# A change to a kernel

A Trainium2 kernel in raw Bass. Each change is traced through the code before it is run; then its result is given, and at the end why.

## The inputs

From the reference program:

~~~python
D_MODEL = 1024
BATCH = 1
SEQ = 1024
DEPTH = 1
DEC_BATCH = 8
DEC_SEQ = 16
PAST_LEN = 256
CHUNK = 64
Q_BLOCK = 128
RET_HEADS = 8
RET_HD = 64
FOX_HEADS = 8
FOX_HD = 64
D_RET = RET_HEADS * RET_HD
D_FOX = FOX_HEADS * FOX_HD
D_MIX = D_RET + D_FOX
IN_COLS = 4 * D_RET + 3 * D_FOX + FOX_HEADS
SPLITS = [D_RET, 2 * D_RET, 3 * D_RET, 4 * D_RET, 4 * D_RET + D_FOX, 4 * D_RET + 2 * D_FOX, 4 * D_RET + 3 * D_FOX]
ROPE_BASE = 10000.0
N_KEYS = 128
N_EXPERTS = N_KEYS * N_KEYS
PEER_HEADS = 8
PEER_DKEY = 256
PEER_HALF = PEER_DKEY // 2
PEER_TOPK = 16
PEER_BLOCK = 128
EPS = 1e-6
kernel_name = 'retention_fox_peer_streaming_step'
F32 = jnp.float32
_drawn_inputs = setup_inputs
def setup_inputs(seed: int = 0) -> dict:
    key = jax.random.key(seed)
    ks = jax.random.split(key, 20)
    nrm = jax.random.normal
    return {
        'x_prompt': nrm(ks[0], (BATCH, SEQ, D_MODEL), F32),
        'x_sample': nrm(ks[1], (DEC_BATCH, DEC_SEQ, D_MODEL), F32),
        'cache_fox_k': nrm(ks[2], (DEPTH, DEC_BATCH, PAST_LEN, FOX_HEADS, FOX_HD), F32),
        'cache_fox_v': nrm(ks[3], (DEPTH, DEC_BATCH, PAST_LEN, FOX_HEADS, FOX_HD), F32),
        'cache_fox_logf': jax.nn.log_sigmoid(2.0 + nrm(ks[4], (DEPTH, DEC_BATCH, PAST_LEN, FOX_HEADS), F32)),
        'state_ret': 0.5 * nrm(ks[5], (DEPTH, DEC_BATCH, RET_HEADS, RET_HD, RET_HD), F32),
        'norm1_g': 1.0 + 0.02 * nrm(ks[6], (DEPTH, D_MODEL), F32),
        'w_in': nrm(ks[7], (DEPTH, D_MODEL, IN_COLS), F32) * (D_MODEL ** -0.5),
        'b_f': 2.0 + 0.5 * nrm(ks[8], (DEPTH, FOX_HEADS), F32),
        'fox_qn_g': 1.0 + 0.02 * nrm(ks[9], (DEPTH, FOX_HEADS, FOX_HD), F32),
        'fox_kn_g': 1.0 + 0.02 * nrm(ks[10], (DEPTH, FOX_HEADS, FOX_HD), F32),
        'ret_out_g': 1.0 + 0.02 * nrm(ks[11], (DEPTH, RET_HEADS, RET_HD), F32),
        'fox_out_g': 1.0 + 0.02 * nrm(ks[12], (DEPTH, FOX_HEADS, FOX_HD), F32),
        'w_out': nrm(ks[13], (DEPTH, D_MIX, D_MODEL), F32) * (D_MIX ** -0.5),
        'norm2_g': 1.0 + 0.02 * nrm(ks[14], (DEPTH, D_MODEL), F32),
        'peer_wq': nrm(ks[15], (DEPTH, D_MODEL, PEER_HEADS * PEER_DKEY), F32) * (D_MODEL ** -0.5),
        'peer_keys': nrm(ks[16], (DEPTH, 2, PEER_HEADS, N_KEYS, PEER_HALF), F32) * (PEER_HALF ** -0.5),
        'peer_u': nrm(ks[17], (DEPTH, N_EXPERTS, D_MODEL), F32) * (D_MODEL ** -0.5),
        'peer_v': nrm(ks[18], (DEPTH, N_EXPERTS, D_MODEL), F32) * (PEER_HEADS ** -0.5),
    }
def setup_inputs(seed=0):
    import zlib
    import numpy as np
    out = dict(_drawn_inputs(seed))
    spreads = {}
    factors = {'fox_qn_g': 3.387,
     'fox_kn_g': 2.723,
     'ret_out_g': 12.222,
     'fox_out_g': 7.645,
     'norm2_g': 7.889}
    for name, (base, spread) in spreads.items():
        noise = np.random.default_rng([zlib.crc32(name.encode()), seed]).standard_normal(out[name].shape)
        drawn = base * np.exp(spread * noise) if base else spread * noise
        out[name] = __import__('jax').numpy.asarray(drawn.astype(out[name].dtype))
    for name, factor in factors.items():
        out[name] = (out[name] * factor).astype(out[name].dtype)
    return out
~~~

## The kernel

This version passes the check below. Parts that the changes do not touch are left out, as marked.

~~~python
import math
import numpy as np
import concourse.bass as bass
from concourse import mybir
from contextlib import ExitStack
F32 = mybir.dt.float32
BF16 = mybir.dt.bfloat16
U32 = mybir.dt.uint32
I32 = mybir.dt.int32
ALU = mybir.AluOpType
ACT = mybir.ActivationFunctionType
AX = mybir.AxisListType
P = 128
D = 1024
KC = D // P
NP_TOK, NB, NS, PAST = 1024, 8, 16, 256
TILES = (NP_TOK + NB * NS) // P
PT = NP_TOK // P
ST = PT
NH, HD = 8, 64
GW = NH * HD
# ... lines 22 to 26 left out
def emit(nc, a):
    ctx = ExitStack()
    with ctx:
        def sb(name, shape, dt=F32):
# ... lines 31 to 33 left out
        M = flat("M", 51488)
# ... lines 35 to 45 left out
        ident = sb("ident", [P, P])
# ... lines 47 to 55 left out
        dec = sb("dec", [P, 2, 2, NH])
# ... lines 57 to 61 left out
        grow = spare[:, GW:GW + D]
# ... lines 63 to 67 left out
        small = sb("small", [P, 64])
# ... lines 69 to 82 left out
                def sem(name):
                    used.append(nc.alloc_semaphore(f"{name}_{len(phases)}"))
                    return used[-1]
# ... lines 86 to 90 left out
        def phase_norm(block, sem, ps):
# ... lines 92 to 98 left out
            xt = Rreg[:, quarter:quarter + TILES * D].rearrange("p (s d) -> p s d", s=TILES)
# ... lines 100 to 117 left out
            def _(sp):
# ... lines 119 to 121 left out
                for t in range(TILES):
                    sp.dma_start(xt[:, t, :], x_rows(t)).then_inc(x_in[t], 16)
                    if t == 0:
                        load_w(RQ, 1, wq_in)
                    if t == 1:
                        for dst, src in turns:
                            sp.dma_start(dst[tuple(slice(None) for _ in dst.shape)], src).then_inc(rot_in, 16)
                for dst, src in loads:
                    sp.dma_start(dst[tuple(slice(None) for _ in dst.shape)], src).then_inc(const_in, 16)
# ... lines 131 to 138 left out
            def _(act):
                act.dma_start(grow1, a["norm1_g"].partition_broadcast(P)
                              .rearrange("p a c -> p (a c)")).then_inc(first_in, 16)
                act.dma_start(ident[:, :], a["c_ident"]).then_inc(first_in, 16)
                def square(t):
# ... lines 144 to 146 left out
                    nc.scalar.activation(junk, xt[:, t, :], ACT.Square, accum_out=small[:, t:t + 1]).then_inc(sq_done, 1)
# ... lines 148 to 257 left out
        def projection(groups, tiles):
            def body(block, sem, ps):
# ... lines 260 to 272 left out
                if with_ff:
                    sq_done, ss_done, rs_done = sem("sq_done"), sem("ss_done"), sem("rs_done")
                    pool_step, out_done = sem("pool_step"), sem("out_done")
# ... lines 276 to 291 left out
                def _(sp):
# ... lines 293 to 304 left out
                    for n, (g, t) in enumerate(steps):
                        if with_ff and n == 6:
                            sp.wait_ge(c_done, 1)
                            sp.dma_start(a["csd"], csum0).then_inc(out_done, 16)
                            sp.wait_ge(ffT, 2)
                            sp.dma_start(a["lft"], lgfT[:, NP_TOK:]).then_inc(out_done, 16)
                            outs += 2
                        if g in (FQ, FK) and with_ff:
                            sp.wait_ge(ev_done, order[n] + 1)
                            src, dk = (qT, "qts") if g == FQ else (kT, "kts")
                            sp.dma_start(a[dk][:, :, t * P:(t + 1) * P], src[:, :, t * P:(t + 1) * P]
                                         ).then_inc(out_done, 16)
# ... lines 317 to 327 left out
                        sp.dma_start(dst, src).then_inc(out_done, 16)
                        outs += 1
                    if with_ff:
                        sp.wait_ge(ff_log, 1)
                        sp.dma_start(a["new_fox_logf_p"][0, 0].rearrange("(t p) h -> p t h", p=P),
                                     lgf[:, 0:PT, :]).then_inc(out_done, 16)
                        sp.dma_start(a["new_fox_logf_s"][0].rearrange("b n h -> (b n) h"),
                                     lgf[:, ST, :]).then_inc(out_done, 16)
                        outs += 2
                    if outs:
                        sp.wait_ge(out_done, 16 * outs)
# ... lines 339 to 341 left out
                def _(pe):
# ... lines 343 to 356 left out
                    for n, (g, t) in enumerate(steps):
# ... lines 358 to 379 left out
                        if with_ff and n == 5:
                            pe.wait_ge(ffT, 1)
                            nc.tensor.transpose(ffpt[:, 0, 0:P], lgf[:, ST, :], ident[:, :]).then_inc(ft_done, 1)
# ... lines 383 to 517 left out
        def phase_retention(block, sem, ps):
# ... lines 519 to 543 left out
            sn_done, sn_out, out_done, oTt, oTm = sem("sn_done"), sem("sn_out"), sem("out_done"), sem("oTt"), sem("oTm")
# ... lines 545 to 553 left out
            def _(sp):
# ... lines 555 to 561 left out
                for s, t in enumerate(ORDER):
                    sp.wait_ge(rg_done, s + 1)
                    sp.dma_start(a["rets"][t], mixo[:, t, 0:GW]).then_inc(out_done, 16)
                    if t in PIECE:
                        r = PIECE[t]
                        sp.wait_ge(sn_out, r + 1)
                        for par in range(2):
                            sp.dma_start(a["new_state_ret_s"][0, :, 2 * r + par].rearrange("b d e -> d b e"),
                                         sadd[64 * par:64 * par + 64, r]).then_inc(out_done, 16)
                        if r == PAIRS - 1:
                            sp.wait_ge(out_done, 16 * (s + 1 + 2 * PAIRS))
                            sp.dma_start(wbuf[:, 1], a["w_in"][0, :, FQ * GW:(FQ + 1) * GW]
                                         .rearrange("(k p) c -> p k c", p=P)).then_inc(fq_in, 16)
                    if t == PT - 1:
                        sp.wait_ge(st_done, PT)
                        for par in range(2):
                            sp.dma_start(a["new_state_ret_p"][0, 0].rearrange("(r q) d e -> q d r e", q=2)[par],
                                         st[64 * par:64 * par + 64]).then_inc(out_done, 16)
                sp.wait_ge(out_done, 16 * (TILES + 2 + 2 * PAIRS))
            @block.tensor
            def _(pe):
                def scores(t, half):
                    s = AT[t]
                    if s >= 1:
                        pe.wait_ge(mask_done, 2 * (s - 1) + half + 1)
# ... lines 587 to 653 left out
                def gate(t, k):
# ... lines 655 to 657 left out
                    if k == 0 and s == 0:
                        pe.wait_ge(wg_in, 16 * KC)
# ... lines 660 to 689 left out
                for c in range(3):
# ... lines 691 to 695 left out
                    for k in range(KC):
                        last = nc.tensor.matmul(ff_bank[c][0:NH, 0:w], ffw[:, k, :], hT[:, k, 512 * c:512 * c + w],
                                                start=(k == 0), stop=(k == KC - 1))
                    last.then_inc(ff_row, 1)
            @block.vector
            def _(dve):
# ... lines 702 to 706 left out
                def mask(t):
                    s = AT[t]
                    for half in range(2):
                        dve.wait_ge(sc_done, 2 * s + half + 1)
# ... lines 711 to 715 left out
                        nc.vector.tensor_tensor(sT[:, s % 2, half], sc[half][:, :, :],
# ... lines 717 to 727 left out
                def spread(r):
# ... lines 729 to 739 left out
                def gated(t):
# ... lines 741 to 744 left out
                    nc.vector.tensor_reduce(small[:, o:o + 8], heads(tmp[:, s % 2, :]), AX.X, ALU.add).then_inc(ss_done, 1)
# ... lines 746 to 753 left out
                    link(nc.vector.tensor_tensor(heads(mixo[:, t, 0:GW]), heads(tmp[:, 4, :]),
                                                 bc(small[:, 32 + o:40 + o].unsqueeze(2), [P, NH, HD]), ALU.mult))
                    dve.sem_inc(rg_done, 1)
                mask(0)
                for s, t in enumerate(ORDER):
# ... lines 759 to 764 left out
                    if s + 1 < TILES and ORDER[s + 1] in PIECE:
                        spread(PIECE[ORDER[s + 1]])
                    gated(t)
            @block.gpsimd
            def _(pool):
                for s in range(TILES):
                    o = 8 * (s % 2)
                    pool.wait_ge(ss_done, s + 1)
                    nc.gpsimd.tensor_scalar(small[:, 16 + o:24 + o], small[:, o:o + 8], 1.0 / HD, EPS,
                                            ALU.mult, ALU.add).then_inc(pool_step, 1)
                    pool.wait_ge(pool_step, s + 1)
                    nc.gpsimd.tensor_tensor(small[:, 32 + o:40 + o], small[:, 16 + o:24 + o], nhalf[:, :], ALU.pow
# ... lines 777 to 805 left out
                act.wait_ge(ff_cp, 3)
        NSEG = 2 * PH
# ... lines 808 to 813 stand in the diff
        FIRST = [FOX.index((g, 0, GT * g)) for g in range(GROUPS)] + [len(FOX)]
        WIDE = [sum(t >= 4 for _, _, t in FOX[:n]) for n in range(len(FOX) + 1)]
# ... lines 816 to 819 left out
        def front_steps():
            rest, choice, banks = [], [], {}
            def add(thread, name, **parts):
                thread.append((name, {e: (p[0], list(p[1:])) for e, p in parts.items()}))
# ... lines 824 to 884 left out
            def values(g, n):
                t, nt = FOX[n][2], len(tiles_of(g))
                add(rest, ("foxv", g, n),
                    pe=(0.1 + 0.33 * (t + 1), ("act", ("foxq" if t >= 4 else "foxp", g, n)),
                        *bank("D", "act", ("foxv", g, n))),
                    act=(0.4, ("pe", ("foxv", g, n))))
                done = n + 1 - FIRST[g]
                if done % (2 * nt) == 0:
                    r = done // (2 * nt) - 1
                    add(rest, ("fout", g, r), pe=(0.9, ("act", ("foxv", g, n)), *bank("C", "dve", ("fout", g, r))),
                        dve=(0.9, ("pe", ("fout", g, r))))
            for g in range(GROUPS):
# ... lines 897 to 939 left out
                def turn_back(i):
                    add(rest, ("hxt", g, i), pe=(2.6, ("dve", ("hxn", g, i)), *bank("AB", "act", ("hxt", g, i))),
                        act=(1.4, ("pe", ("hxt", g, i))),
                        sp=(32.0 if g and i == GT - 1 else 6.0, ("act", ("hxt", g, i))))
                for step in ("n0 t0 n1 m00 t1 n2 m01 m02 m03 a0 m10 t2 x0 m11 m12 b0 m13 a1 "
                             "m20 x1 m21 b1 m22 m23 a2 x2").split():
# ... lines 946 to 952 left out
                    elif kind == "m":
                        q = int(step[2])
                        c, half = divmod(q, 2)
                        held = bank("CD"[c], "dve", ("hadd", g, i)) if half == 0 else []
                        add(rest, ("hmm", g, i, q),
                            pe=(3.8, ("act", ("hturn", g, i)), ("sp", ("hload", g)), *held))
                    elif kind == "a":
                        add(rest, ("hadd", g, i), dve=(1.5, ("pe", ("hmm", g, i, 3))), act=(1.2, ("dve", ("hadd", g, i))),
                            sp=(60.0 if g else 20.0, ("dve", ("hadd", g, i)), ("pe", ("hmm", g, i, 3))))
                        add(rest, ("hpow2", g, i), pool=(1.2, ("act", ("hadd", g, i))))
                    elif kind == "x":
                        old = [("pe", ("hxt", g, i - 2))] if i >= 2 else []
# ... lines 965 to 974 left out
                def score_keys(i):
                    old = [("dve", ("rtop", g, i - 2, 4))] if i >= 2 else []
                    add(rest, ("rscore", g, i), pe=(1.4, ("act", ("rturn", g, i)), ("sp", ("hxt", g, GT - 1)),
                                                    *bank("D", "act", ("rscore", g, i))),
# ... lines 979 to 985 stand in the diff
                            add(rest, ("rload", g, i // GT), sp=(42.0, ("pe", ("rscore", g, i - 1))))
                        data = ("sp", ("hload" if g == 0 else "hadd" if b < 2 else "rload", g)
                                + (() if g == 0 else (GT - 1,) if b < 2 else (b - 1,)))
                        last = [("act", ("hxt", g, block_of(g, i)[1]))]
# ... lines 990 to 1022 left out
        def deal(threads):
# ... lines 1024 to 1028 left out
            due, done, did = {e: [[] for _ in range(count[e] + 1)] for e in engines}, {}, {e: 0 for e in engines}
            landed, dots, tanh, freed = [], [], [], []
            mbytes = {"load": 4.0, "loadq": 0.8, "pload": 3.6, "phts": 1.5, "hload": 5.7, "hadd": 0.5, "hxt": 0.5,
# ... lines 1032 to 1040 left out
            def step_start(e, th):
# ... lines 1042 to 1044 left out
                if any(d not in done for d in need):
                    return None
                return max([free[e]] + [done[d] + 0.1 for d in need])
            def work_ready(e):
# ... lines 1049 to 1051 left out
                if e == "pool":
                    moved = done.get(("act", ("rexp", i // P // GT, i // P % GT)))
                    if moved is None or i >= NR and (i - NR) // 4 >= len(freed):
                        return None
                    empty = 0.0 if i < 5 else done.get(("pe", ("rq", 0, 5 if i < 7 else 7, 1)))
                    if empty is None:
# ... lines 1058 to 1063 stand in the diff
                if e == "pe":
# ... lines 1065 to 1072 stand in the diff
            def hoped(e):
                if e not in ("act", "pe") or 4 * did[e] + 3 >= len(landed):
                    return math.inf
                return max(landed[4 * did[e] + 3] + 1.3, free["dve"]) + (0.5 if e == "act" else 1.2)
            while True:
# ... lines 1078 to 1097 left out
                if th is not None:
# ... lines 1099 to 1102 left out
                    done[(e, name)] = start + parts[e][0]
                    if e == "sp" and landed:
                        backlog += 2.4 * (mbytes[name[0]] + (4.7 if name[0] in ("hadd", "hxt") and name[2] == GT - 1 else 0.0))
# ... lines 1106 to 1127 left out
            assert all(at[e][th] == len(queue[e][th]) for e in engines for th in range(len(threads)))
            return due
# ... lines 1130 to 1136 stand in the diff
            W0 = 26112
            kTg = M[:, W0:W0 + 4096].rearrange("p (r n) -> p r n", r=PAIRS)
            vg = M[:, W0 + 4096:W0 + 8192].rearrange("p (t c) -> p t c", t=PT)
            ck = M[:, W0:W0 + 2048].rearrange("p (s j c) -> p s j c", s=2, j=2)
            cv = M[:, W0 + 2048:W0 + 4096].rearrange("p (s j c) -> p s j c", s=2, j=2)
            vnew = M[0:NS, W0 + 4096:W0 + 8192].rearrange("p (b c) -> p b c", b=NB)
            def wout(g):
                o = W0 if g else 8192
                return M[:, o:o + 8192].rearrange("p (k c) -> p k c", k=KC)
            def wq(g, b):
                o = 4096 * b if g == 0 and b < 2 else W0 + 4096 * (b % 2)
                return M[:, o:o + 4096].rearrange("p (k c) -> p k c", k=KC)
            fq = M[:, 34304:35840].rearrange("p (r n) -> p r n", r=PAIRS)
            mix = M[:, 35840:38912].rearrange("p (t c) -> p t c", t=GT)
            S0 = 38912
            S = M[:, S0:S0 + 10528]
# ... lines 1153 to 1161 left out
            ckT = M[:, 34304:35328].rearrange("p (r n) -> p r n", r=PAIRS)
            psT = M[:, 35328:35712].rearrange("p (j m) -> p j m", j=3)
# ... lines 1164 to 1166 left out
            hTl = [(M[:, 35840:38912], S[:, 0:3072])[i // 3][:, D * (i % 3):D * (i % 3 + 1)].rearrange("p (k n) -> p k n", k=KC)
                   for i in range(LATE)]
            p_out = [M[:, 34304 + GW * i:34304 + GW * (i + 1)] for i in range(2)]
            p_turn = [M[:, 35328:35840], S[:, 7944:8456]]
            p_work, p_gain = S[:, 8456:8968], [S[:, 8968 + GW * i:8968 + GW * (i + 1)] for i in range(2)]
            p_sq = [spare[:, GW + D:], S[:, 9992:10504]]
            pw = [M[:, W0 + 4096 * i:W0 + 4096 * (i + 1)].rearrange("p (k c) -> p k c", k=KC) for i in range(2)]
            mT = S[:, 0:2048].rearrange("p (s k n) -> p s k n", s=2, k=KC)
            xt = S[:, 2048:5120].rearrange("p (i d) -> p i d", i=GT)
            xn = S[:, 5120:7168].rearrange("p (s d) -> p s d", s=2)
            xT = S[:, 7456:10528].rearrange("p (i k n) -> p i k n", i=GT, k=KC)
# ... lines 1178 to 1194 left out
            oh0 = M[:, 8192:9216].rearrange("p (k j) -> p k j", j=TOPK)
            keys2 = S[:, 5904:6928].rearrange("p (s i n) -> p s i n", s=2, i=4)
            keys4 = [M[:, o:o + 1024].rearrange("p (s i n) -> p s i n", s=2, i=4) for o in (37888, 34304)]
            def keysT(g, b):
                return keys2[:, b % 2] if g else keys4[b // 2][:, b % 2]
            sq = spare[:, GW + D:]
# ... lines 1201 to 1212 left out
            EF = ps("ef", [P, 2, 512])
            yp = ps("yp", [P, D])
# ... lines 1215 to 1227 left out
            pnd, ptr, pte, pva = (sem(x) for x in ("pnd", "ptr", "pte", "pva"))
            pt_out, pk_out, pv_out = ([sem(x + "0"), sem(x + "1")] for x in ("pt_out", "pk_out", "pv_out"))
# ... lines 1230 to 1236 stand in the diff
            gate_done, moved, g_moved = sem("gate_done"), sem("moved"), sem("g_moved")
# ... lines 1238 to 1245 stand in the diff
                def load_decay(u):
                    g, h = u // NH, u % NH
# ... lines 1248 to 1259 left out
                def load_hT(part):
                    for i in range(GT * part, GT * part + GT):
                        sp.dma_start(hTl[i].rearrange("p k n -> p (k n)"), a["hts"][GT + i]).then_inc(ph_in[part], 16)
                def load_wout(g, chunks=range(KC)):
                    for k in chunks:
                        sp.dma_start(wout(g)[:, k, :], a["w_out"][0, k * P:(k + 1) * P, :]).then_inc(w_in[k], 16)
                def front(step):
                    kind, g, arg = step[0], step[1], step[2:]
                    if kind == "pload":
                        q = arg[0]
                        if q == 0:
                            sp.wait_ge(q_mm, 10)
# ... lines 1272 to 1278 stand in the diff
                                     .rearrange("(k p) c -> p k c", p=P)).then_inc(pw_in[q % 2], 16)
                        if q == 0:
# ... lines 1281 to 1322 left out
                    elif kind == "loadq":
                        t0 = GT * g
                        if g:
                            sp.wait_ge(gate_done, t0)
                            sp.dma_start(fq, a["qts"][:, :, t0 * P:(t0 + GT) * P]).then_inc(fq_in, 16)
                            sp.dma_start(mix[:, :, 0:GW], a["rets"][t0:t0 + GT].rearrange("t p c -> p t c")
# ... lines 1329 to 1363 left out
                    elif kind == "hload":
                        sp.wait_ge(ofin, 4 * g + 4)
                        for i in range(GT):
# ... lines 1367 to 1369 left out
                            sp.dma_start(xt[:, i, :], src).then_inc(x_in, 16)
# ... lines 1371 to 1375 left out
                    elif kind == "hadd":
                        t = GT * g + arg[0]
                        sp.wait_ge(x1_add, 2 * t + 2)
                        sp.dma_start(a["x1"][t], xt[:, arg[0], :]).then_inc(x1_out, 16)
# ... lines 1380 to 1384 left out
                            load_wq(g, 0)
                            load_wq(g, 1)
# ... lines 1387 to 1393 stand in the diff
                    elif kind == "rload":
                        b = arg[0] + 1
# ... lines 1396 to 1398 left out
                            sp.wait_ge(s_mm, 4 * GT * g + GT * (b - 1))
                            sp.dma_start(keysT(g, b), a["keys_t"][:, 4 * b:4 * b + 4, :]).then_inc(key_in[b], 16)
# ... lines 1401 to 1409 stand in the diff
                             .rearrange("p a c -> p (a c)")).then_inc(g2_in, 16)
                sp.dma_start(e32[:, :], a["c_e32"]).then_inc(e32_in, 16)
                for t in range(TILES):
# ... lines 1413 to 1433 stand in the diff
                sp.wait_ge(pk_out[0], 8 * LATE)
                sp.wait_ge(pk_out[1], 8 * LATE)
# ... lines 1436 to 1438 left out
            def _(pool):
                steps_done = [0]
                def rsqrt(src, dst, scale):
                    nc.gpsimd.tensor_scalar(dst, src, scale, EPS, ALU.mult, ALU.add).then_inc(pstep, 1)
                    steps_done[0] += 1
                    pool.wait_ge(pstep, steps_done[0])
                    return nc.gpsimd.tensor_tensor(dst, dst, nhalf[:, 0:dst.shape[1]], ALU.pow)
                def front(step):
# ... lines 1447 to 1461 left out
                    elif kind == "hpow":
                        i = step[2]
                        pool.wait_ge(hs_done, GT * g + i + 1)
                        rsqrt(small[:, 8 * i:8 * i + 8], small[:, 24 + 8 * i:32 + 8 * i], 1.0 / HD).then_inc(rs_done, 1)
# ... lines 1466 to 1472 stand in the diff
                        pool.wait_ge(moved, 16 * t + 4 * (s + 1))
                    if n >= NR and n % 4 == NR % 4:
# ... lines 1475 to 1486 left out
            def _(act):
# ... lines 1488 to 1519 left out
                def front(step):
# ... lines 1521 to 1549 left out
                    elif kind == "spread":
# ... lines 1551 to 1594 left out
                    elif kind == "hadd":
                        t = GT * g + arg[0]
                        act.wait_ge(x1_add, 2 * t + 2)
                        if t >= 1:
                            act.wait_ge(xsq, t)
                        nc.scalar.activation(xT[:, GT - 1].rearrange("p k n -> p (k n)"), xt[:, arg[0], :], ACT.Square,
                                             accum_out=small[:, 48 + arg[0]:49 + arg[0]]).then_inc(xsq, 1)
                    elif kind == "hxt":
                        t = GT * g + arg[0]
                        act.wait_ge(xt_mm, t + 1)
                        nc.scalar.copy(xT[:, arg[0], 0:4, :], four(half_ab[0]))
                        nc.scalar.copy(xT[:, arg[0], 4:8, :], four(half_ab[1])).then_inc(xT_ev, 1)
# ... lines 1607 to 1618 left out
                    elif kind == "rscore":
# ... lines 1620 to 1623 left out
                        if arg[0] == 0:
                            act.wait_ge(x1_out, 16 * GT * (g + 1))
# ... lines 1626 to 1638 left out
                def spread_x(t, j):
                    if t >= 1:
                        act.wait_ge(dot_done, t * P - 3 + j)
                    for half in range(2):
                        act.wait_ge(rep_mm, 8 * t + 2 * j + half + 1)
                        nc.scalar.copy(xrep[:, j, 512 * half:512 * half + 512], EF[:, half, :]).then_inc(xr_ev, 1)
# ... lines 1645 to 1660 left out
            def _(pe):
# ... lines 1662 to 1710 left out
                def front(step):
                    kind, g, arg = step[0], step[1], step[2:]
                    if kind == "pmm":
                        j, half = arg
# ... lines 1715 to 1746 left out
                    elif kind == "fout":
# ... lines 1748 to 1750 left out
                        for i in range(nt):
                            last = nc.tensor.transpose(four(C)[:, i, :], oTs[:, u % 2, i, :], ident[:, :])
                        last.then_inc(otr_mm, 1)
                    elif kind == "skeys":
                        b = arg[0]
                        if b < NB:
                            pe.wait_ge(ck_in[b % 2], 16 * (b // 2 + 1))
                            claim("AB", kt_ev, b + 1)
                            for r in range(PAIRS):
                                for j in range(2):
                                    last = nc.tensor.transpose(four(half_ab[r // 2])[:, 2 * (r % 2) + j, :],
                                                               ck[:, b % 2, j, r * P:(r + 1) * P], ident[:, :])
                            last.then_inc(kt_mm, 1)
                        if b >= 1:
                            pe.wait_ge(spn, b)
                            claim("D", so_ev, 2 * b)
                            for j in range(2):
                                nc.tensor.transpose(four(Dk)[:, j, :], pns[:, j * P:(j + 1) * P], ident[:, :])
                            nc.tensor.transpose(four(Dk)[0:NS, 2, :], pns[:, PAST:PAST + NS], ident[:, :]).then_inc(st_mm, 1)
# ... lines 1770 to 1799 left out
                    elif kind == "sback":
                        pe.wait_ge(so_ev, 2 * NB)
                        claim("A", fT_ev, 1)
                        for r in range(PAIRS):
                            last = nc.tensor.transpose(four(half_ab[0])[:, r, :], foT[:, r, :], ident[:, :])
                        last.then_inc(fT_mm, 1)
                    elif kind == "hturn":
# ... lines 1807 to 1809 left out
                        for k in range(KC):
                            last = nc.tensor.transpose(four(half_ab[k // 4])[:, k % 4, :],
                                                       mix[:, arg[0], k * P:(k + 1) * P], ident[:, :])
                        last.then_inc(t_mm, 1)
                    elif kind == "hmm":
                        t, (c, half) = GT * g + arg[0], divmod(arg[1], 2)
                        if arg[1] == 0:
                            pe.wait_ge(m_ev, t + 1)
                        if half == 0:
                            claim("CD"[c], x1_add, 2 * t + c + 1)
                        for k in range(4 * half, 4 * half + 4):
                            if arg[0] == 0 and c == 0:
                                pe.wait_ge(w_in[k], 16 * (g + 1))
                            last = nc.tensor.matmul((C, Dk)[c][:, :], mT[:, t % 2, k, :],
                                                    wout(g)[:, k, 512 * c:512 * c + 512],
                                                    start=(k == 0), stop=(k == KC - 1))
                        if half:
                            last.then_inc(y_mm, 1)
                    elif kind == "hxt":
                        t = GT * g + arg[0]
                        pe.wait_ge(xn_done, t + 1)
                        claim("AB", xT_ev, t + 1)
                        for k in range(KC):
                            last = nc.tensor.transpose(four(half_ab[k // 4])[:, k % 4, :],
                                                       xn[:, t % 2, k * P:(k + 1) * P], ident[:, :])
                        last.then_inc(xt_mm, 1)
                    elif kind == "rq":
                        i, half = 4 * GT * g + arg[0], arg[1]
                        b, tt = block_of(g, arg[0])
                        if half == 0:
                            pe.wait_ge(xT_ev, GT * g + tt + 1)
                            pe.wait_ge(wq_in[b], 16 * (g + 1))
                            claim("AB"[i % 2], q_cp, i + 1)
                        for k in range(4 * half, 4 * half + 4):
                            last = nc.tensor.matmul(half_ab[i % 2], xT[:, tt, k, :], wq(g, b)[:, k, :],
                                                    start=(k == 0), stop=(k == KC - 1))
                        if half:
                            last.then_inc(q_mm, 1)
                    elif kind == "rturn":
# ... lines 1849 to 1851 left out
                        for s in range(4):
                            last = nc.tensor.transpose(four(C)[:, s, :], qsb[:, i % 2, s * P:(s + 1) * P], ident[:, :])
                        last.then_inc(qt_mm, 1)
                    elif kind == "rscore":
# ... lines 1856 to 1859 left out
                        claim("D", sc_ev, i + 1)
# ... lines 1861 to 1863 left out
                        last.then_inc(s_mm, 1)
                def fox_bank(n):
# ... lines 1866 to 1893 stand in the diff
                        for step in due["pe"][32 * t + k]:
                            front(step)
# ... lines 1896 to 1902 left out
            def _(dve):
# ... lines 1904 to 1940 left out
                def choose(g, tt, h0, h1, oh):
# ... lines 1942 to 2000 left out
                    for half in range(2):
                        for q in range(TOPK * h0, TOPK * h1, 64):
                            o = oh
                            dl(nc.vector.tensor_tensor(o, bc(cif[:, half, q:q + 64].unsqueeze(2), [P, 64, TOPK]),
# ... lines 2005 to 2010 left out
                            dl(nc.vector.tensor_reduce(sel[:, half, q:q + 64], o, AX.X, ALU.add))
# ... lines 2012 to 2019 left out
                def front(step):
# ... lines 2021 to 2097 left out
                    elif kind == "hsum":
                        t = GT * g + arg[0]
                        dve.wait_ge(sq_done, t + 1)
                        nc.vector.tensor_reduce(small[:, 8 * arg[0]:8 * arg[0] + 8], heads(sq), AX.X, ALU.add
                                                ).then_inc(hs_done, 1)
                    elif kind == "hnorm":
# ... lines 2104 to 2107 left out
                        dl(nc.vector.tensor_tensor(heads(mix[:, i, GW:]), heads(mix[:, i, GW:]),
                                                   bc(small[:, 24 + 8 * i:32 + 8 * i].unsqueeze(2), [P, NH, HD]), ALU.mult))
                        nc.vector.tensor_tensor(mix[:, i, GW:], mix[:, i, GW:], gain_fox[:, :],
                                                ALU.mult).then_inc(mix_done, 1)
                    elif kind == "hadd":
                        t, i = GT * g + arg[0], arg[0]
                        dve.wait_ge(x_in, 16 * GT * (g + 1))
                        for c in range(2):
                            dve.wait_ge(y_mm, 2 * t + c + 1)
                            nc.vector.tensor_tensor(xt[:, i, 512 * c:512 * c + 512], (C, Dk)[c][:, :],
                                                    xt[:, i, 512 * c:512 * c + 512], ALU.add).then_inc(x1_add, 1)
                    elif kind == "hxn":
                        t, i = GT * g + arg[0], arg[0]
                        dve.wait_ge(xrs, t + 1)
                        if i == 0:
# ... lines 2123 to 2130 stand in the diff
                        i, p = arg
                        if g == 0 and i == 0:
# ... lines 2133 to 2138 left out
                    elif kind == "rgate":
# ... lines 2140 to 2142 left out
                        dl(nc.vector.reciprocal(small[:, 56:64], ssum))
                        if t >= 1:
                            dve.wait_ge(g_moved, 16 * t)
                        nc.vector.tensor_tensor(gate[:, :].rearrange("p (h n) -> p h n", h=PH), ef,
                                                bc(small[:, 56:64].unsqueeze(2), [P, PH, TOPK]), ALU.mult
                                                ).then_inc(gate_done, 1)
                def dot(t, s):
                    n = t * P + s
                    dve.wait_ge(uv_in[n % NR], 16 * (n // NR) + 16)
                    if s < 4:
                        dve.wait_ge(xr_ev, 8 * t + 2 * s + 2)
                    row = ring[n % NR][:, 0:D]
# ... lines 2155 to 2157 left out
                def weigh(t, k):
# ... lines 2159 to 2175 left out
                    nc.vector.scalar_tensor_tensor(out=strips[:, n % 2], in0=bc(g[:, 2, :].unsqueeze(2), [P, 4, 32]),
                                                   scalar=1.0, in1=exg[:, :, :], op0=ALU.add, op1=ALU.mult
# ... lines 2178 to 2185 stand in the diff
                            front(step)
                        if t == 0 and s == 0:
                            dve.wait_ge(e32_in, 16)
                        dot(t, s)
                        if s % 4 == 3:
# ... lines 2191 to 2196 stand in the diff
        program(phase_norm)
        program(projection([RK, RV], [TILES] * 3))
# ... lines 2199 to 2202 left out
def shape_constants():
# ... lines 2204 to 2214 left out
    dec = np.stack([np.exp(grown), np.exp(-grown) * HD ** -0.5])
# ... lines 2216 to 2231 left out
    return {
# ... lines 2233 to 2236 left out
        "c_dec": np.ascontiguousarray(dec.transpose(2, 0, 1, 3)).astype(f), "c_sdec": sdec.astype(f),
# ... lines 2238 to 2244 left out
_OUTS = [("y_prompt", (1, NP_TOK, D)), ("y_sample", (NB, NS, D)),
# ... lines 2246 to 2249 left out
def kernel(**inputs):
# ... lines 2251 to 2258 left out
    data["c_wff"] = np.ascontiguousarray(
        np.asarray(inputs["w_in"])[0, :, 7 * GW:].reshape(KC, P, NH).transpose(1, 0, 2))
# ... lines 2261 to 2263 left out
    for name, v in data.items():
        arrays[f"in_{name}"] = v
# ... lines 2266 to 2272 stand in the diff
    emit(nc, a)
    r = _run(nc, [arrays], core_ids=[0])
    return tuple(r.results[0][f"out_{name}"] for name, _ in _OUTS)
~~~

## The check

Each version is built for the chip and then run in the instruction-level simulator with its race detector on. The run must end, and the outputs must be finite and agree with the reference within bounds. A version can fail by a data race, a semaphore race, a deadlock, NaN or inf, wrong values, a read of memory that it has not written, or a refusal by the build. The simulator fills memory that was never written with NaN and refuses most reads of bytes that still belong to an earlier tile.

## Change 1, to the kernel above

~~~diff
--- before.py
+++ after.py
@@ -808,6 +808,7 @@
         GROUPS = 3
         GT = TILES // GROUPS
         NR = 9
+        ROW = P - 20
         def tiles_of(g):
             return [t for t in range(GT * g, GT * g + GT) if t < PT]
         FOX = [(g, h, t) for g in range(GROUPS) for h in range(NH) for t in tiles_of(g)]
@@ -979,7 +980,7 @@
                         act=(0.7, ("pe", ("rscore", g, i)), *old))
                 for i in range(n + 1):
                     if g == 0 and i == 5:
-                        add(rest, ("spread", g), pe=(5.0, ("sp", ("hxt", g, GT - 1))), act=(5.0, ("pe", ("spread", g))))
+                        add(rest, ("spread", g), dve=(1.3, ("sp", ("hxt", g, GT - 1))), pe=(5.0, ("dve", ("spread", g))), act=(5.0, ("pe", ("spread", g))))
                     if i < n:
                         b = block_of(g, i)[0]
                         if g and i % GT == 0 and 1 <= i // GT < 3:
@@ -1058,6 +1059,8 @@
                         return None
                     return max(moved, empty, freed[(i - NR) // 4] if i >= NR else 0.0)
                 if e == "dve":
+                    if i % P == ROW and i // P + 1 < TILES and ("sp", ("hadd", (i // P + 1) // GT, GT - 1)) not in done:
+                        return None
                     return None if i >= len(landed) or summing() else landed[i]
                 if e == "act":
                     return None if 4 * i + 3 >= len(dots) or spreading() else dots[4 * i + 3] + 0.5
@@ -1065,8 +1068,7 @@
                     return None if i >= len(tanh) else tanh[i] + 0.5
                 t, k = divmod(i, 3)
                 need = (P * t + 3, P * t + 3, P * t + 3)[k] if i else -1
-                stored = (("hxt", t // GT, GT - 1) if i == 0 else ("hxt", 0, 0), ("hadd", t // GT, GT - 1),
-                          ("hxt", min(t + 1, TILES - 1) // GT, GT - 1))[k]
+                stored = ("hadd", (min(t + 1, TILES - 1) if k == 2 else 0) // GT, GT - 1)
                 if need >= len(dots) or ("sp", stored) not in done:
                     return None
                 return max(done[("sp", stored)], dots[need] if need >= 0 else 0.0)
@@ -1130,7 +1132,7 @@
         def phase_tail(block, sem, ps):
             ring = [M[:, 2 * i * D:2 * (i + 1) * D] for i in (4, 5, 6, 7, 8, 0, 1, 2, 3)]
             xrep = M[:, 18432:22528].rearrange("p (j d) -> p j d", j=4)
-            xTn = M[:, 22528:23552].rearrange("p (k n) -> p k n", k=KC)
+            x1b = M[:, 22528:23552]
             xb = M[:, 23552:24576]
             idxH = M[:, 24576:25344].bitcast(I32).rearrange("p (t k j) -> p t k j", t=6, j=4)
             gateH = M[:, 25344:26112].rearrange("p (t k j) -> p t k j", t=6, j=4)
@@ -1230,7 +1232,7 @@
             w_in, g2_in = [sem(f"w_in{k}") for k in range(KC)], sem("g2_in")
             sq_done, hs_done, pstep, rs_done, mix_done = (sem(x) for x in ("sq_done", "hs_done", "pstep", "rs_done", "mix_done"))
             t_mm, m_ev, y_mm, x1_add, x1_out = (sem(x) for x in ("t_mm", "m_ev", "y_mm", "x1_add", "x1_out"))
-            xsq, xrs, xn_done, xt_mm, xT_ev, xT_out = (sem(x) for x in ("xsq", "xrs", "xn_done", "xt_mm", "xT_ev", "xT_out"))
+            xsq, xrs, xn_done, xt_mm, xT_ev = (sem(x) for x in ("xsq", "xrs", "xn_done", "xt_mm", "xT_ev"))
             wq_in, key_in = [sem(f"wq_in{b}") for b in range(4)], [sem(f"key_in{b}") for b in range(4)]
             q_mm, q_cp, qt_mm, qT_ev, s_mm, sc_ev = (sem(x) for x in ("q_mm", "q_cp", "qt_mm", "qT_ev", "s_mm", "sc_ev"))
             top_done, sel_done, csub, gexp = (sem(x) for x in ("top_done", "sel_done", "csub", "gexp"))
@@ -1238,8 +1240,9 @@
             uv_in = [sem(f"uv_in{i}") for i in range(NR)]
             dot_done, uv_free, strip_done = sem("dot_done"), sem("uv_free"), sem("strip_done")
             gel1, gel2, elink, e32_in = sem("gel1"), sem("gel2"), sem("elink"), sem("e32_in")
-            xTn_in, rep_mm, xr_ev = sem("xTn_in"), sem("rep_mm"), sem("xr_ev")
-            y_out, xb_in, out_done = sem("y_out"), sem("xb_in"), sem("out_done")
+            x1b_in, x1b_used, row_done = sem("x1b_in"), sem("x1b_used"), sem("row_done")
+            rep_mm, xr_ev, y_out, out_done = sem("rep_mm"), sem("xr_ev"), sem("y_out"), sem("out_done")
+            rst = dec.rearrange("p a b h -> p (a b h)")[:, 0:TILES]
             due = deal(front_steps())
             @block.sync
             def _(sp):
@@ -1272,7 +1275,7 @@
                             sp.wait_ge(s_mm, 8)
                         if q == 1:
                             sp.wait_ge(q_mm, 4 * GT)
-                            sp.wait_ge(xT_out, 16 * GT)
+                            sp.wait_ge(xT_ev, GT)
                         if q == 2:
                             sp.wait_ge(pz, LATE)
                         sp.dma_start(pw[q % 2], a["w_in"][0, :, (FQ + q) * GW:(FQ + q + 1) * GW]
@@ -1387,7 +1390,6 @@
                     elif kind == "hxt":
                         t = GT * g + arg[0]
                         sp.wait_ge(xT_ev, t + 1)
-                        sp.dma_start(a["xts"][t], xT[:, arg[0]].rearrange("p k n -> p (k n)")).then_inc(xT_out, 16)
                         if g and arg[0] == GT - 1:
                             for b in range(2):
                                 sp.dma_start(keysT(g, b), a["keys_t"][:, 4 * b:4 * b + 4, :]).then_inc(key_in[b], 16)
@@ -1401,9 +1403,11 @@
                 def load_cache(b, name, dst, sems):
                     sp.dma_start(dst[:, b % 2], a[name][0, b].rearrange("(j p) h d -> p j (h d)", p=P)
                                  ).then_inc(sems[b % 2], 16)
-                def load_xTn(t):
-                    sp.wait_ge(xT_out, 16 * GT * (t // GT + 1))
-                    sp.dma_start(xTn.rearrange("p k n -> p (k n)"), a["xts"][t]).then_inc(xTn_in, 16)
+                def load_x1(t):
+                    sp.wait_ge(x1_out, 16 * GT * (t // GT + 1))
+                    if t >= 1:
+                        sp.wait_ge(x1b_used, t)
+                    sp.dma_start(x1b, a["x1"][t]).then_inc(x1b_in, 16)
                 for step in due["sp"][0][:1]:
                     front(step)
                 sp.dma_start(grow[:, :], a["norm2_g"].partition_broadcast(P)
@@ -1413,21 +1417,16 @@
                     for step in due["sp"][3 * t][0 if t else 1:]:
                         front(step)
                     if t == 0:
-                        load_xTn(0)
+                        load_x1(0)
                     else:
                         sp.wait_ge(y_out, t)
                         sp.dma_start(a["y_prompt"][0, (t - 1) * P:t * P, :], xb).then_inc(out_done, 16)
                     for step in due["sp"][3 * t + 1]:
                         front(step)
-                    if t >= 1:
-                        sp.wait_ge(out_done, 16 * t)
-                    sp.wait_ge(x1_out, 16 * GT * (t // GT + 1))
-                    sp.dma_start(xb, a["x1"][t]).then_inc(xb_in, 16)
                     for step in due["sp"][3 * t + 2]:
                         front(step)
                     if t + 1 < TILES:
-                        sp.wait_ge(xr_ev, 8 * t + 8)
-                        load_xTn(t + 1)
+                        load_x1(t + 1)
                 sp.wait_ge(y_out, TILES)
                 sp.dma_start(a["y_sample"].rearrange("b t d -> (b t) d"), xb).then_inc(out_done, 16)
                 sp.wait_ge(out_done, 16 * TILES)
@@ -1466,7 +1465,7 @@
                     elif kind == "hpow2":
                         i = step[2]
                         pool.wait_ge(xsq, GT * g + i + 1)
-                        rsqrt(small[:, 48 + i:49 + i], small[:, 51 + i:52 + i], 1.0 / D).then_inc(xrs, 1)
+                        rsqrt(small[:, 48 + i:49 + i], rst[:, GT * g + i:GT * g + i + 1], 1.0 / D).then_inc(xrs, 1)
                 def gather(n):
                     t, s = n // P, n % P
                     if s < 4:
@@ -1866,28 +1865,33 @@
                     return AB[:, :] if FOX[n][2] >= 4 else half_ab[n % 2]
                 def replicate_x(t, j):
                     if j == 0:
-                        pe.wait_ge(xTn_in, 16 * (t + 1))
+                        pe.wait_ge(row_done, t + 1)
                     for half in range(2):
                         piece = 8 * t + 2 * j + half
                         if piece >= 2:
                             pe.wait_ge(xr_ev, piece - 1)
-                        for k in range(4):
-                            for b in range(4):
-                                last = nc.tensor.matmul(EF[32 * b:32 * b + 32, half, k * P:(k + 1) * P],
-                                                        xTn[:, 4 * half + k, 32 * j:32 * j + 32], ident[:, :],
-                                                        start=True, stop=True)
+                        for b in range(4):
+                            last = nc.tensor.matmul(EF[32 * b:32 * b + 32, half, :], ident[:, 32 * j:32 * j + 32],
+                                                    xb[:, 512 * half:512 * half + 512], start=True, stop=True)
                         last.then_inc(rep_mm, 1)
                 def add_v(t, k):
                     n = 32 * t + k
                     if k == 0 and t >= 1:
                         pe.wait_ge(y_out, t)
+                    if k == 0:
+                        pe.wait_ge(x1b_in, 16 * (t + 1))
+                        for c in range(2):
+                            for j in range(4):
+                                last = nc.tensor.matmul(yp[32 * j:32 * j + 32, 512 * c:512 * c + 512], ident[:, 32 * j:32 * j + 32],
+                                                        x1b[:, 512 * c:512 * c + 512], start=True, stop=False)
+                        last.then_inc(x1b_used, 1)
                     pe.wait_ge(strip_done, n + 1)
                     for c in range(2):
                         for j in range(4):
                             last = nc.tensor.matmul(yp[32 * j:32 * j + 32, 512 * c:512 * c + 512],
                                                     strips[:, n % 2, j, :],
                                                     ring[(4 * n + j) % NR][:, D + 512 * c:D + 512 * c + 512],
-                                                    start=(k == 0), stop=(k == 31))
+                                                    start=False, stop=(k == 31))
                     last.then_inc(uv_free, 1)
                 for t in range(TILES):
                     for k in range(32):
@@ -2123,8 +2127,10 @@
                             dve.wait_ge(g2_in, 16)
                         if t >= 2:
                             dve.wait_ge(xt_mm, t - 1)
-                        nc.vector.scalar_tensor_tensor(out=xn[:, t % 2, :], in0=xt[:, i, :], scalar=small[:, 51 + i:52 + i],
+                        nc.vector.scalar_tensor_tensor(out=xn[:, t % 2, :], in0=xt[:, i, :], scalar=rst[:, t:t + 1],
                                                        in1=grow[:, :], op0=ALU.mult, op1=ALU.mult).then_inc(xn_done, 1)
+                    elif kind == "spread":
+                        make_row(0)
                     elif kind == "rtop":
                         top(g, *arg)
                     elif kind == "rcand":
@@ -2178,8 +2184,16 @@
                                                    ).then_inc(strip_done, 1)
                 def finish(t):
                     dve.wait_ge(uv_free, 32 * (t + 1))
-                    dve.wait_ge(xb_in, 16 * t + 16)
-                    nc.vector.tensor_tensor(xb, yp[:, :], xb, ALU.add).then_inc(y_out, 1)
+                    if t + 1 < TILES:
+                        dve.wait_ge(rep_mm, 8 * t + 16)
+                    nc.vector.tensor_copy(xb, yp[:, :]).then_inc(y_out, 1)
+                def make_row(t):
+                    dve.wait_ge(x1b_in, 16 * (t + 1))
+                    dve.wait_ge(xrs, t + 1)
+                    if t >= 2:
+                        dve.wait_ge(out_done, 16 * (t - 1))
+                    nc.vector.scalar_tensor_tensor(out=xb, in0=x1b, scalar=rst[:, t:t + 1], in1=grow[:, :],
+                                                   op0=ALU.mult, op1=ALU.mult).then_inc(row_done, 1)
                 for t in range(TILES):
                     for s in range(P):
                         for step in due["dve"][t * P + s]:
@@ -2191,6 +2205,8 @@
                             weigh(t, s // 4)
                         if s == 2 and t >= 1:
                             finish(t - 1)
+                        if s == ROW and t + 1 < TILES:
+                            make_row(t + 1)
                 for step in due["dve"][P * TILES]:
                     front(step)
                 finish(TILES - 1)
@@ -2266,7 +2282,7 @@
         a[name] = nc.dram_tensor(f"in_{name}", v.shape, mybir.dt.from_np(v.dtype), kind="ExternalInput").ap()
     for name, shape in _OUTS:
         a[name] = nc.dram_tensor(f"out_{name}", shape, F32, kind="ExternalOutput").ap()
-    for name, shape in (("x1", (TILES, P, D)), ("xts", (TILES, P, D)), ("hts", (TILES, P, D)), ("rets", (TILES, P, GW)),
+    for name, shape in (("x1", (TILES, P, D)), ("hts", (TILES, P, D)), ("rets", (TILES, P, GW)),
                         ("qts", (P, PAIRS, TILES * P)), ("kts", (P, PAIRS, TILES * P)), ("csd", (NH, NP_TOK)),
                         ("lft", (NH, P))):
         a[name] = nc.dram_tensor(f"{name}_scratch", shape, F32, kind="Internal").ap()
~~~

### Trace

1. Hunks in order.
 - `ROW = P - 20` is 108.
 - Step "spread" gains a DVE part.
 - `deal` gates DVE work at ROW, and the SP `stored` condition becomes "hadd".
 - M[22528:23552] changes from `xTn` to `x1b`.
 - Semaphores `xT_out`, `xTn_in` and `xb_in` go. `x1b_in`, `x1b_used` and `row_done` come.
 - `rst` views nine columns of `dec`.
 - The pload wait becomes `xT_ev, GT`.
 - The "xts" store goes, and `load_x1` replaces `load_xTn`.
 - The SP loop loses the xb load with its `out_done, 16 * t` wait, and the `xr_ev, 8 * t + 8` wait.
 - hpow2 and hxn use `rst`.
 - `replicate_x` reads `xb`.
 - `add_v` seeds yp from `x1b`.
 - `finish` becomes a copy, and `make_row` is added.
 - "xts" DRAM scratch goes.

2. Values of `replicate_x`. Stationary `ident[:, 32*j:32*j+32]` is K=128, M=32, and moving xb is 512 fp32 columns. Output row m of quadrant b is xb row 32j+m. The old form gave xTn[n, k, 32j+m], which is the same normalised row. The output is 2 KiB, one bank, at partitions 32b. Legal and equal in value.

3. Does the seed in `add_v` survive in PSUM? For each c and j, one `start=True` matmul covers quadrant j of bank c of yp and gives x1b row 32j+m. The Trainium skill's PSUM page limits a first_mm clear to that bank and the quadrants written, so j=1 does not clear j=0. The strip matmuls at k=0..31 use `start=False` on the same columns, where the bits are set, so they add. The sum is x1 plus experts, as the old ADD gave.

4. The seed overwrites yp while `finish(t-1)` may read it? `pe.wait_ge(y_out, t)` stands before the seed for t≥1. Closed.

5. `x1b` reuse. `load_x1(1)` waits `x1b_used, 1`, which the seed of tile 0 increments. `make_row(0)` also reads x1b, on DVE. PE passed `row_done` ≥ 1 in replicate_x(0, 0), and dots 0..3 need those replicates before strip 0 exists. The exact PE placement is in lines left out, but replication of tile t logically precedes add_v(t, 0), since strip_done depends on dot 3. For t=4, x1b_used 5 follows row_done 5 in the same way. x1b_in has one load in flight at a time, because load t+1 waits for a PE that waited for load t.

6. `rst`: hpow2 writes column t, and `xrs, t + 1` guards both hxn and make_row(t). No later tile reuses the column. `dec` belongs to the retention side, and no printed tail line reads it. Whether `dec` is a handle or an AP is in lines left out; `rearrange` on a tensor is an accepted form.

7. The pload wait: the "hxt" store used to read xT, and it is gone. ACT writes xT before `xT_ev` 3, and the wait follows. The remaining PE reads of xT are behind `q_mm, 4 * GT`. Closed.

8. Deadlock at ROW. In tile t, DVE waits x1b_in 16(t+2). SP issues load_x1(t+1) after y DMA t, which needs finish(t-1) at s=2, before s=108. It also needs x1b_used t+1, set at add_v(t, 0), likewise early. For t=2 the load needs x1_out of group 1, and `deal` refuses DVE work at ROW until ("sp", ("hadd", 1, 2)) is placed. An SP hxt step placed between that and the load could wait for an hxn behind ROW, if DVE reached ROW so early. The selection lines are left out, so this stays a small possibility only.

9. Does finish at s=2 of tile t+1 hang on `rep_mm, 8 * t + 16`? It needs all eight pieces of tile t+1. spread_x(t+1, 3) waits dot_done 128(t+1), already met. Replicate piece 7 waits for xr_ev of piece 5. add_v(t+1, 0) needs strip 0, after dot 3, so it cannot precede replicate j=3 in a working order. No cycle.

10. `xb` now carries two things, rows and outputs. Its accesses by time:
 - make_row(0) writes, and PE reads 8 pieces.
 - Tile 0, s=108: make_row(1) writes. Dot 3 waited `xr_ev` 8, which follows rep_mm 8, so the PE reads are over.
 - Tile 1, s=2: finish(0) writes after rep_mm 16. y_out 1 leads SP to DMA y tile 0 (out_done 16).
 - Tile 1, s=108: make_row(2) waits out_done 16·1. Ordered.
 - Middle, tile 4: finish(3) leads to the 4th DMA, and make_row(5) waits 16·4 = 64. Ordered. finish(4) is later on DVE, so it inherits that.
 - Tile 7: finish(6) leads to the 7th DMA, and make_row(8) waits 16·7 = 112. Ordered.
 - Tile 8, s=2: finish(7) writes xb. y_out 8 leads to the 8th DMA, reading xb into y_prompt rows 896..1023, out_done 128.
 - Tile 8, s=108: `t + 1 < TILES` is false, so there is no make_row(9).
 - After the loop: `finish(TILES - 1)` writes xb.

11. What orders that last write after the 8th DMA's read? finish(8) waits `uv_free` 288. Its rep_mm wait is skipped, and its body has no out_done wait. DVE last saw out_done at 112. Through PE: add_v(8, 0) waits y_out 8 and x1b_in 144; load_x1(8) was issued in SP's tile 7, before the 8th DMA. The gathers, dots and strips carry no knowledge of out_done. SP itself waits out_done only at `16 * TILES`, after y_out 9. In the old code SP waited out_done 16·8 before loading x1 into xb, and finish(8) waited `xb_in` 144. Both are removed with no substitute here.

12. The distance is about 125 dots, so the DMA has long finished in time and the values would be right. But no semaphore path ties its read to the DVE write, and the Trainium skill's DMA page names the completion semaphore as the ordering a kernel has.

13. Ranking: the xb conflict between the y_prompt DMA of tile 7 and the tensor_copy of finish(8) is present on every schedule. The hang of step 8 depends on unseen dealing. The forecast is a data race on xb in the tail.

Verdict before the run: it fails with a data race (chance of passing: 8 in 100).

### Result

The version failed with a data race.

~~~text
RaceCondition: Single-core race (core 0)
WRITE(M) without proper synchronization with prior op READ(M) that updates out_done_5 to 128, but this WRITE only waited on out_done_5 >= 112. The prior op is SDMA packets on HWDGE queue of SP (qSPDynamicHW) engines 0,1,2,3,4,5,6,7,8,9,10,11,12,13,14,15 (#267 on engine 0).
Prior Instruction I-2643 :  SP DMACopy wait:S[y_out_5]>=8 out=[dt.float32@out_y_prompt_set+917504:[[1024, 128], [1, 1024]]] in=[dt.float32@M_set+23552:[[51488, 128], [1, 1024]]] queue=qSPDynamicHW mode=Copy oob_is_err=True cce_op=AluOpType.bypass single_packet=False ant_dge_precooked=True  update:S[out_done_5]+=16
Current Instruction I-23467 : DVE TensorCopy wait:S[uv_free_5]>=288 out=[dt.float32@M_set+23552:[[51488, 128], [1, 1024]]] in=[dt.float32@yp_5_set:[[1024, 128], [1, 1024]]]  update:S[y_out_5]++1
~~~

## Trying a fix

Step 11 already found this. The message's read at out_done 128 is SP's DMA of tile 7 from M column 23552, which is xb. Its write is the tensor_copy of finish(8), waiting uv_free 288. The 112 comes from make_row(8). A wait for 16 * 8 has to stand before that copy.

~~~diff
--- before.py
+++ after.py
@@ -2187,4 +2187,6 @@
                     if t + 1 < TILES:
                         dve.wait_ge(rep_mm, 8 * t + 16)
+                    else:
+                        dve.wait_ge(out_done, 16 * t)
                     nc.vector.tensor_copy(xb, yp[:, :]).then_inc(y_out, 1)
                 def make_row(t):
~~~

For t = 8 the new branch waits for 128, the count that the eighth DMA completes. That DMA needs only y_out 8 from finish(7), and the ninth increment follows the wait through y_out 9, so neither a cycle nor a miscount arises. Earlier finishes inherit their wait from make_row(t + 1). The race lay on the last output write, so little remains hidden except wrong values, in the seed of yp or in rst, and both were traced sound. Chance of passing: 90 in 100.

The patched version passed the check.

The passing run confirms that the wait for 128 orders the last copy into `xb` behind the eighth store, and that no other fault stops this version in the simulator; the patched version was not run on a chip. The patch cures the fault. It gives up the overlap of that copy with the store, which the kernel before the change did not allow either. The same wait could stand just before the call `finish(TILES - 1)`.

## Why change 1 failed

The rule comes from the Trainium skill's DMA page: only the full completion count, not a part of it, shows that a DMA has finished with its bytes, so in this kernel the copy of `finish(8)`, with which DVE rewrites the buffer, has to stand behind that count. Before the change, SP's `sp.wait_ge(out_done, 16 * t)` ahead of the x1 load, and DVE's `dve.wait_ge(xb_in, 16 * t + 16)` after it, put every `finish` from the second on behind the previous store.

On a chip the program is equally unordered: a delayed store could send tile 8's rows to tile 7's output. About 125 dots lie between, so damage is unlikely; not run.

The trace in hindsight. The forecast was right, by the right cause. Steps 10 and 11 decided it, and both hold. Step 5 rested on PE placement left out, step 6 on the form of `dec`, step 8 on the dealer's selection lines, step 9 on a working order. The patched version passed with those parts unchanged, so no hang, seed error or `rst` fault appears in the simulator. Step 12's claim that the failing version's values would be right was not tested, since the race ended that run.

To carry over. When a change removes a reload whose waits also protected a shared buffer, list every later writer of that buffer. Count the completion wait of the last trip separately, where a guard such as `t + 1 < TILES` skips the step that carries it.
